# A change to a kernel

A Trainium2 kernel in Tile for eight cores. Each change is traced through the code before it is run; then its result is given, and at the end why.

## The inputs

From the reference program:

~~~python
D_MODEL = 1024
BATCH = 1
SEQ = 512
DEPTH = 2
D_MIX = D_MODEL
D_RNN = D_MIX // 2
RNN_HEADS = 8
RNN_BLOCK = D_RNN // RNN_HEADS
CONV_WIDTH = 4
CONV_PAD = (2, 1)
LRU_C = 8.0
GLA_HEADS = 4
GLA_DV_TOTAL = D_MIX - D_RNN
GLA_DK_TOTAL = GLA_DV_TOTAL // 2
GLA_DV = GLA_DV_TOTAL // GLA_HEADS
GLA_DK = GLA_DK_TOTAL // GLA_HEADS
GLA_RANK = 16
GLA_TAU = 16.0
GLA_CHUNK = 64
D_FF = ((8 * D_MODEL + 2) // 3 + 255) // 256 * 256
D_IN = 2 * D_RNN + 2 * GLA_DK_TOTAL + 2 * GLA_DV_TOTAL + 2 * GLA_RANK
RMS_EPS = 1e-6
kernel_name = 'hymba_rglru_gla_encoder'
_drawn_inputs = setup_float32
def setup_float32(seed: int = 0) -> dict:
    key = jax.random.key(0)
    ks = jax.random.split(key, 24)
    L = DEPTH
    def nrm(k, shape, scale):
        return jax.random.normal(k, shape, jnp.float32) * scale
    def gain(k, shape):
        return 1.0 + nrm(k, shape, 0.02)
    u = jax.random.uniform(ks[10], (L, 2, D_RNN), jnp.float32, minval=0.9, maxval=0.999)
    a = u ** (1.0 / LRU_C)
    lam = jnp.log(a) - jnp.log1p(-a)
    return {
        'x': nrm(ks[0], (BATCH, SEQ, D_MODEL), 1.0),
        'mix_norm_pre': gain(ks[1], (L, D_MODEL)),
        'mix_norm_post': gain(ks[2], (L, D_MODEL)),
        'w_in': nrm(ks[3], (L, D_MODEL, D_IN), D_MODEL ** -0.5),
        'conv_w': nrm(ks[4], (L, CONV_WIDTH, D_RNN), CONV_WIDTH ** -0.5),
        'conv_b': nrm(ks[5], (L, D_RNN), 0.01),
        'lru_w_a': nrm(ks[6], (L, 2, RNN_HEADS, RNN_BLOCK, RNN_BLOCK), RNN_BLOCK ** -0.5),
        'lru_b_a': nrm(ks[7], (L, 2, D_RNN), 0.01),
        'lru_w_x': nrm(ks[8], (L, 2, RNN_HEADS, RNN_BLOCK, RNN_BLOCK), RNN_BLOCK ** -0.5),
        'lru_b_x': nrm(ks[9], (L, 2, D_RNN), 0.01),
        'lru_lambda': lam,
        'rnn_out_norm': gain(ks[11], (L, D_RNN)),
        'gla_w_gate': nrm(ks[12], (L, 2, GLA_RANK, GLA_DK_TOTAL), GLA_RANK ** -0.5),
        'gla_b_gate': nrm(ks[13], (L, 2, GLA_DK_TOTAL), 0.1),
        'gla_out_norm': gain(ks[14], (L, GLA_DV)),
        'w_out': nrm(ks[15], (L, D_MIX, D_MODEL), D_MIX ** -0.5),
        'ffn_norm_pre': gain(ks[16], (L, D_MODEL)),
        'ffn_norm_post': gain(ks[17], (L, D_MODEL)),
        'w_ffn_gate': nrm(ks[18], (L, D_MODEL, D_FF), D_MODEL ** -0.5),
        'w_ffn_up': nrm(ks[19], (L, D_MODEL, D_FF), D_MODEL ** -0.5),
        'w_ffn_down': nrm(ks[20], (L, D_FF, D_MODEL), D_FF ** -0.5),
    }
def setup_float32(seed=0):
    import zlib
    import numpy as np
    out = dict(_drawn_inputs(seed))
    spreads = {}
    factors = {'lru_b_a': 28.504,
     'lru_b_x': 8.0,
     'rnn_out_norm': 8.666,
     'gla_out_norm': 14.314,
     'ffn_norm_post': 3.333}
    for name, (base, spread) in spreads.items():
        noise = np.random.default_rng([zlib.crc32(name.encode()), seed]).standard_normal(out[name].shape)
        drawn = base * np.exp(spread * noise) if base else spread * noise
        out[name] = __import__('jax').numpy.asarray(drawn.astype(out[name].dtype))
    for name, factor in factors.items():
        out[name] = (out[name] * factor).astype(out[name].dtype)
    return out
def setup_inputs():
    return {k: jnp.asarray(v).astype(jnp.bfloat16) for k, v in setup_float32(0).items()}
~~~

## The kernel

This version passes the check below.

~~~python
import numpy as np
import ml_dtypes
import concourse.bass as bass
from concourse import mybir
BF = mybir.dt.bfloat16
F32 = mybir.dt.float32
ACT = mybir.ActivationFunctionType
ALU = mybir.AluOpType
ET = mybir.EngineType
G8 = [list(range(8))]
ALL = ("core_a", "core_b", "hbm")
HEAD = ("core_a", "core_b")
L = 2
EPS = 1e-6
FF = 352
FFC = [(0, 128), (128, 128), (256, 96)]
KMAP = [h * 4 + c for c in range(4) for h in range(2)]
HALF = [slice(0, 64), slice(64, 128)]
FULL = slice(0, 128)
LNEXP = "natural_log_exp_and_others"
def input_shard_spec():
    return {
        "x": (None, ALL, None),
        "conv_w": (None, None, ALL),
        "conv_b": (None, ALL),
        "lru_w_a": (None, None, ALL, None, None),
        "lru_b_a": (None, None, ALL),
        "lru_w_x": (None, None, ALL, None, None),
        "lru_b_x": (None, None, ALL),
        "lru_lambda": (None, None, ALL),
        "gla_w_gate": (None, None, None, HEAD),
        "gla_b_gate": (None, None, HEAD),
        "w_ffn_gate": (None, None, ALL),
        "w_ffn_up": (None, None, ALL),
        "w_ffn_down": (None, ALL, None),
    }
def _consts():
    p = np.arange(128)
    ident = np.eye(128)
    same = p[:, None] // 64 == p[None, :] // 64
    pair = (same & (p[:, None] % 32 == p[None, :] % 32)).astype(float)
    trif = (same & (p[:, None] <= p[None, :])).astype(float)
    trib = (same & (p[:, None] >= p[None, :])).astype(float)
    top = np.zeros((128, 64)); top[:64] = np.eye(64)
    bot = np.zeros((128, 64)); bot[64:] = np.eye(64)
    onr = np.zeros((128, 64)); onr[:64] = 1
    ong = np.zeros((128, 64)); ong[64:] = 1
    sel = np.zeros((128, 2, 32))
    for t in range(2):
        for i in range(16):
            sel[i::16, t, t * 16 + i] = 1
    return np.concatenate([ident, pair, trif, trib, top, bot, onr, ong, sel.reshape(128, 64)], 1).astype(ml_dtypes.bfloat16)
NCON = 128 * 4 + 64 * 5
def kernel(tc, ins, outs):
    nc = tc.nc
    out = outs[0]
    mm = nc.tensor.matmul
    act = nc.scalar.activation
    V = nc.vector
    P = nc.gpsimd
    def stt(o, in0, scalar, in1, op0, op1, **kw):
        V.scalar_tensor_tensor(out=o, in0=in0, scalar=scalar, in1=in1, op0=op0, op1=op1, **kw)
    def tt(o, a, b, op, eng=None):
        (eng or V).tensor_tensor(out=o, in0=a, in1=b, op=op)
    cdram = nc.inline_tensor(_consts(), name="kconsts")
    with (
        tc.sbuf_pool(name="cst", bufs=1) as cst,
        tc.sbuf_pool(name="wts", bufs=1) as wts,
        tc.sbuf_pool(name="wk", bufs=1) as wk,
        tc.sbuf_pool(name="sm", bufs=2) as sm,
        tc.psum_pool(name="ps", bufs=1) as ps,
    ):
        def bank(i, name, shape=(128, 512), dt=F32):
            return ps.tile(list(shape), dt, name=name, tag=f"b{i}", bufs=1)
        def small(name, shape, dt=F32):
            return ps.tile(list(shape), dt, name=name, tag="sm", bufs=1)
        x32 = cst.tile([128, 512], F32, name="x32")
        xb = cst.tile([128, 512], BF, name="xb")
        con = cst.tile([128, NCON], BF, name="con")
        gT = cst.tile([128, 2, L, 8], BF, name="gT")
        cwb = cst.tile([64, L, 4], BF, name="cwb")
        prm = cst.tile([128, 4, L], BF, name="prm")
        wlr = cst.tile([128, 2, L, 128], BF, name="wlr")
        wgt = cst.tile([33, L, 128], BF, name="wgt")
        gout = cst.tile([128, L], BF, name="gout")
        P.memset(wgt[:], 0.0)
        P.memset(wlr[:], 0.0)
        for a in range(2):
            (nc.sync if a == 0 else nc.scalar).dma_start(out=xb[HALF[a], :], in_=ins["x"][0, a * 32:a * 32 + 32, :].rearrange("r (h c) -> h r c", h=2))
        nc.scalar.dma_start(out=con[:, 0:256], in_=cdram[:, 0:256])
        P.dma_start(out=gT[:, 0], in_=ins["mix_norm_pre"].rearrange("l (k p) -> p l k", p=128))
        pid = nc.sync.partition_id()
        def win_tile(l):
            w = wts.tile([128, 8, 448], BF, name=f"win{l}")
            src = ins["w_in"][l].rearrange("(k p) e -> p k e", p=128)
            h64 = (pid // 2) * 64
            segs = [
                (0, pid * 64, 64), (64, 2528, 64), (128, h64 + 1024, 64), (192, h64 + 1280, 64),
                (384, pid * 64 + 1536, 64), (256, pid * 64 + 512, 64), (320, pid * 64 + 2048, 64),
            ]
            def load(ids):
                for dst, off, n in [segs[i] for i in ids]:
                    sl = src[:, :, off:off + n] if isinstance(off, int) else src[:, :, bass.ds(off, n)]
                    nc.sync.dma_start(out=w[:, :, dst:dst + n], in_=sl)
            return w, load
        win0 = win_tile(0)
        win0[1]([0, 1])
        nc.sync.dma_start(out=cwb[:], in_=ins["conv_w"].rearrange("l k c -> c l k"))
        for d in range(2):
            dd = slice(d * 64, d * 64 + 64)
            nc.sync.dma_start(out=wgt[d * 16:d * 16 + 16, :, dd], in_=ins["gla_w_gate"][:, d].rearrange("l r e -> r l e"))
            nc.sync.dma_start(out=wgt[32:33, :, dd], in_=ins["gla_b_gate"][:, d:d + 1, :].rearrange("l d e -> d l e"))
        for j, key in ((2, "lru_lambda"), (0, "lru_b_a"), (1, "lru_b_x")):
            P.dma_start(out=prm[:, j, :], in_=ins[key].rearrange("l d c -> (d c) l"))
        for d in range(2):
            dd = slice(d * 64, d * 64 + 64)
            P.dma_start(out=prm[dd, 3, :], in_=ins["conv_b"].rearrange("l c -> c l"))
        nc.sync.dma_start(out=con[:, 256:], in_=cdram[:, 256:])
        def load_small():
            for d in range(2):
                dd = slice(d * 64, d * 64 + 64)
                nc.sync.dma_start(out=wlr[dd, 0, :, dd], in_=ins["lru_w_a"][:, d, 0].rearrange("l i j -> i l j"))
                nc.sync.dma_start(out=wlr[dd, 1, :, dd], in_=ins["lru_w_x"][:, d, 0].rearrange("l i j -> i l j"))
        def load_small2():
            for l in range(L):
                nc.sync.dma_start(out=gout[0:64, l:l + 1], in_=ins["rnn_out_norm"][l, bass.ds(pid * 64, 64)].rearrange("(c o) -> c o", o=1))
                nc.sync.dma_start(out=gout[64:128, l:l + 1], in_=ins["gla_out_norm"][l, bass.ds((pid % 2) * 64, 64)].rearrange("(c o) -> c o", o=1))
            nc.sync.dma_start(out=gT[:, 1], in_=ins["ffn_norm_pre"].rearrange("l (k p) -> p l k", p=128))
        def load_gpost(key, l):
            g = wts.tile([128, 512], BF, name=f"{key}{l}")
            for p in range(4):
                h = p % 2
                nc.sync.dma_start(out=g[p * 32:p * 32 + 32, :], in_=ins[key][l, h * 512:(h + 1) * 512].partition_broadcast(32))
            return g
        def load_out(l):
            wo = wts.tile([128, 8, 1024], BF, name=f"wo{l}")
            V.memset(wo[0:1, 0, 0:1], 0.0)
            nc.sync.dma_start(out=wo[0:64, :, :], in_=ins["w_out"][l, 0:512, :].rearrange("(s p) e -> p s e", p=64))
            nc.sync.dma_start(out=wo[64:128, :, :], in_=ins["w_out"][l, 512:1024, :].rearrange("(s p) e -> p s e", p=64))
            return wo, load_gpost("mix_norm_post", l)
        def load_gu(l):
            wgu = []
            for key in ("w_ffn_gate", "w_ffn_up"):
                w = wts.tile([128, 8, FF], BF, name=f"{key}{l}")
                V.memset(w[0:1, 0, 0:1], 0.0)
                nc.sync.dma_start(out=w[:], in_=ins[key][l].rearrange("(k p) e -> p k e", p=128))
                wgu.append(w)
            return wgu
        def load_down(l):
            wd = wts.tile([128, 3, 1024], BF, name=f"wd{l}")
            V.memset(wd[0:1, 0, 0:1], 0.0)
            for c, (o, n) in enumerate(FFC):
                nc.sync.dma_start(out=wd[0:n, c, :], in_=ins["w_ffn_down"][l, o:o + n, :])
            g2 = load_gpost("ffn_norm_post", l)
            return wd, g2
        ident = con[:, 0:128]
        trif = con[:, 256:384]
        trib = con[:, 384:512]
        top = con[:, 512:576]
        bot = con[:, 576:640]
        onr = con[:, 640:704]
        ong = con[:, 704:768]
        selt = con[:, 768:832].rearrange("p (t m) -> p t m", t=2)
        pair32 = cst.tile([128, 128], F32, name="pair32")
        epsD = cst.tile([128, 1], F32, name="epsD")
        scl = cst.tile([128, 1], F32, name="scl")
        xr = cst.tile([64, 515], BF, name="xr")
        lrt = cst.tile([33, 512], BF, name="lrt")
        dz = cst.tile([128, 8], F32, name="dz")
        S = cst.tile([128, 513], BF, name="S")
        vz = cst.tile([128, 4, 2, 64], BF, name="vz")
        scr = cst.tile([128, 512], BF, name="scr")
        V.memset(epsD[:], EPS)
        V.memset(scl[0:64, :], 1.0 / 512)
        V.memset(scl[64:128, :], 1.0 / 128)
        V.memset(scr[:], 0.0)
        V.memset(xr[:, 0:2], 0.0)
        V.memset(xr[:, 514:515], 0.0)
        V.memset(lrt[32:33, :], 1.0)
        V.memset(dz[:], 0.0)
        V.memset(S[:], 0.0)
        V.memset(vz[:], 0.0)
        prm32 = cst.tile([128, L, 5], F32, name="prm32")
        spt = cst.tile([128, L], F32, name="spt")
        cw32 = cst.tile([64, L, 4], F32, name="cw32")
        cwd = cst.tile([64, L, 4, 64], BF, name="cwd")
        gout32 = cst.tile([128, L], F32, name="gout32")
        def warm(n):
            pw = ps.tile([128, 512], F32, name="pw", tag="pw", bufs=1)
            for _ in range(n):
                mm(pw[:], scr[:, 0:128], scr[:], start=True, stop=True)
        def lnexp_rsqrt(o, src, scale, tmp):
            act(tmp, src, ACT.Ln, scale=scale, bias=epsD[:])
            act(o, tmp, ACT.Exp, scale=-0.5)
        def tiny(name, w=1):
            return sm.tile([128, w], F32, name=name, tag=name)
        def new_evs():
            return [wk.tile([128, 2, 8, 64], BF, name=f"ev{c}", tag=f"ev{c}", bufs=2) for c in range(4)]
        def full_rhs(evs):
            return [evs[k // 2][:, k % 2].rearrange("p R r -> p (R r)") for k in range(8)]
        def half_rhs(evs, k, a):
            return evs[k // 2][:, k % 2, :, a * 32:a * 32 + 32]
        def half_cols(ap, a):
            return ap.rearrange("m (R a r) -> m a R r", R=8, a=2)[:, a]
        def scale_rows(ps_, rh):
            n = ps_.stop - ps_.start
            dg = wk.tile([128, n], BF, name=f"dg{ps_.start}_{n}")
            V.tensor_scalar(out=dg[ps_, :], in0=ident[ps_, ps_], scalar1=rh[ps_, :], scalar2=None, op0=ALU.mult)
            return dg
        def send_rows(cc, sem0, l, which, ps_, xn, dg, evs, nwarm=0):
            n = ps_.stop - ps_.start
            na = n // 64
            pt = bank(5, f"pt{n}", [128, 4, n])
            if nwarm:
                warm(nwarm)
            for c in range(4):
                mm(pt[:, c, :], xn[ps_, c * 128:(c + 1) * 128], dg[ps_, :], start=(c == 0), stop=(c == 3))
            sent = []
            for c in range(4):
                mine = wk.tile([128, 2, na * 32], BF, name=f"mine{ps_.start}_{n}_{c}")
                tt(mine[:].rearrange("p h (a r) -> p h a r", a=na), pt[:, c, :].rearrange("p (a h r) -> p h a r", a=na, h=2),
                   gT[:, which, l, :].rearrange("p (h c) -> p c h", h=2)[:, c].unsqueeze(2).unsqueeze(3).broadcast_to([128, 2, na, 32]), ALU.mult)
                r0 = ps_.start // 2
                dst = evs[c][:, :, :, r0:r0 + na * 32]
                sem = cc.sems[sem0 + c]
                sent.append((sem, cc.remote_dma_broadcast_einops(dst, mine[:], remote_sem=sem, repeat="R p k r -> S p k R r"), dst))
            return sent
        def wait_sends(cc, sent):
            for sem, inc, dst in sent:
                cc.wait_inc(sem, inc, acquire=[dst])
        class Residual:
            def __init__(self, g, ssx):
                self.g, self.ssx = g, ssx
                self.st = tiny("st", 9)
                self.mg = wk.tile([128, 512], F32, name="mg")
                self.xn = wk.tile([128, 512], BF, name="xn")
                for key, n in (("r", 1), ("lt", 1), ("lt2", 1), ("t1", 1), ("ssn", 1), ("cd", 2), ("rh", 1)):
                    setattr(self, key, tiny(key, n))
                self.jk = [wk.tile([128, 512], BF, name=f"junk{j}") for j in range(3)]
            def stats(self, p, srcs, last=False):
                st, mg, g, jk = self.st, self.mg, self.g, self.jk
                self.n = n = len(srcs)
                ws = [src.shape[-1] for src in srcs]
                cs = [slice(sum(ws[:i]), sum(ws[:i + 1])) for i in range(n)]
                def acc(j, i):
                    return st[p, 3 * i + j:3 * i + j + 1]
                def ssq(i):
                    act(jk[0][p, cs[i]], srcs[i], ACT.Square, accum_out=acc(0, i))
                def ssg(i):
                    act(jk[1][p, cs[i]], mg[p, cs[i]], ACT.Square, accum_out=acc(1, i))
                def gain(i):
                    tt(mg[p, cs[i]], srcs[i], g[p, cs[i]], ALU.mult)
                def dot(i):
                    stt(jk[2][p, cs[i]], x32[p, cs[i]], 2.0, mg[p, cs[i]], ALU.mult, ALU.mult, accum_out=acc(2, i))
                if last:
                    for i in range(n):
                        ssq(i)
                        gain(i)
                    return
                gain(0)
                ssq(0)
                if n == 3:
                    dot(0)
                    ssg(0)
                for i in range(1, n):
                    gain(i)
                    ssq(i)
                for i in range(1 if n == 3 else 0, n):
                    dot(i)
                    if i < n - 1:
                        ssg(i)
                i = n - 1
                stt(jk[1][p, cs[i]], mg[p, cs[i]], 1.0, mg[p, cs[i]], ALU.mult, ALU.mult, accum_out=acc(1, i))
            def total(self, p, last=False):
                w = 1 if last else 3
                self.pss = small("pss", [128, 3])
                for i in range(self.n):
                    mm(self.pss[p, 0:w], pair32[p, p], self.st[p, 3 * i:3 * i + w], start=(i == 0), stop=(i == self.n - 1))
            def rms(self, p):
                act(self.lt[p], self.pss[p, 0:1], ACT.Ln, bias=epsD[p])
                act(self.r[p], self.lt[p], ACT.Exp, scale=-0.5)
            def finish(self, p):
                V.tensor_copy(self.cd[p], self.pss[p, 1:3])
                stt(self.t1[p], self.cd[p, 0:1], self.r[p], self.cd[p, 1:2], ALU.mult, ALU.add)
            def next_rms(self, p):
                act(self.lt2[p], self.t1[p], ACT.Ln, scale=self.r[p], bias=self.ssx[p])
                act(self.rh[p], self.lt2[p], ACT.Exp, scale=-0.5)
            def carry(self, p):
                stt(self.ssn[p], self.t1[p], self.r[p], self.ssx[p], ALU.mult, ALU.add)
            def write(self, p, c=slice(0, 512)):
                stt(self.xn[p, c], self.mg[p, c], self.r[p], x32[p, c], ALU.mult, ALU.add)
            def update(self):
                stt(x32[:], self.mg[:], self.r[:], x32[:], ALU.mult, ALU.add)
        def proj_in(w, pA, pL, evs, a, ks):
            for k in ks:
                for p_, o, c0 in ((pA, 0, 0), (pL, 64, 64)):
                    dst = p_[o:o + 64, :]
                    if a is None:
                        mm(dst, w[:, KMAP[k], c0:c0 + 64], full_rhs(evs)[k], start=(k == 0), stop=(k == 7))
                    else:
                        mm(half_cols(dst, a), w[:, KMAP[k], c0:c0 + 64], half_rhs(evs, k, a), start=(k == 0), stop=(k == 7))
        def copy_in(pA, pL, a):
            act(half_cols(lrt[0:32, :], a), half_cols(pL[96:128, :], a), ACT.Copy)
            V.tensor_copy(half_cols(xr[:, 2:514], a), half_cols(pA[0:64, :], a))
        def proj_qk(w, pq, c0, evs, a, ks):
            for k in ks:
                for o in (0, 64):
                    mm(half_cols(pq[o:o + 64, :], a), w[:, KMAP[k], c0:c0 + 64], half_rhs(evs, k, a), start=(k == 0), stop=(k == 7))
        with tc.manual_schedule(engines={ET.PE, ET.Activation, ET.DVE, ET.SP, ET.Pool}):
            nc.scalar.preload_act_table_set(LNEXP)
            V.tensor_scalar(out=pair32[:], in0=con[:, 128:256], scalar1=1.0 / 1024, scalar2=None, op0=ALU.mult)
            V.tensor_copy(x32[:], xb[:])
            st0 = tiny("st0")
            jx = wk.tile([128, 512], BF, name="jx")
            act(jx[:], xb[:], ACT.Square, accum_out=st0[:])
            warm(7)
            ps0 = small("pss", [128, 3])
            mm(ps0[:, 0:1], pair32[:], st0[:], start=True, stop=True)
            warm(2)
            ssx = tiny("ssn")
            rh = tiny("rh")
            lnexp_rsqrt(rh[:], ps0[:, 0:1], 1.0, tiny("lt2")[:])
            V.tensor_scalar(out=ssx[:], in0=ps0[:, 0:1], scalar1=EPS, scalar2=None, op0=ALU.add)
            xn = xb
            w, wload = win0
            evs = new_evs()
            for l in range(L):
                if l == 0:
                    nc.scalar.preload_act_table(ACT.Softplus)
                    with tc.collective(replica_groups=G8, shared_outs=[e[:] for e in evs], sems=4) as cc:
                        dg = scale_rows(FULL, rh)
                        wait_sends(cc, send_rows(cc, 0, l, 0, FULL, xn, dg, evs))
                    warm(6)
                    V.memset(wlr[0:1, 0, 0, 0:1], 0.0)
                    V.memset(w[0:1, 0, 128:129], 0.0)
                    load_small()
                    wload([2, 3])
                    wload([4, 5, 6])
                    load_small2()
                    act(spt[:], prm[:, 2, :], ACT.Softplus, scale=-1.0)
                    V.tensor_copy(cw32[:], cwb[:])
                    for ll in range(L):
                        for k in range(4):
                            V.tensor_scalar(out=cwd[:, ll, k, :], in0=con[0:64, 0:64], scalar1=cw32[:, ll, k:k + 1], scalar2=None, op0=ALU.mult)
                    V.tensor_scalar(out=prm32[:, :, 0:2].rearrange("p l j -> p j l"), in0=prm[:, 0:2, :], scalar1=0.5, scalar2=None, op0=ALU.mult)
                    V.tensor_copy(prm32[:, :, 2], prm[:, 3, :])
                    V.tensor_scalar(out=prm32[:, :, 3], in0=spt[:], scalar1=4.0, scalar2=None, op0=ALU.mult)
                    V.tensor_scalar(out=prm32[:, :, 4], in0=spt[:], scalar1=-4.0, scalar2=None, op0=ALU.mult)
                rhs = full_rhs(evs)
                def projk(p, c0, n, ks, o=0):
                    for k in ks:
                        mm(p[o:o + n, :], w[:, KMAP[k], c0:c0 + n], rhs[k], start=(k == 0), stop=(k == 7))
                def dupk(p, c0, ks):
                    for k in ks:
                        for o in (0, 64):
                            mm(p[o:o + 64, :], w[:, KMAP[k], c0:c0 + 64], rhs[k], start=(k == 0), stop=(k == 7))
                if l == 0:
                    pA, pL, pq, pk = bank(2, "pA"), bank(3, "pL"), bank(4, "pq"), bank(1, "pk")
                    proj_in(w, pA, pL, evs, None, range(8))
                else:
                    pA, pL, pq, pk = pre
                    proj_in(w, pA, pL, evs, 1, range(8))
                    update()
                for b in range(min(l, 1), 2):
                    copy_in(pA, pL, b)
                wo, g1 = load_out(l)
                if l:
                    proj_qk(w, pq, 128, evs, 1, range(5))
                pz = bank(0, "pz", [128, 4, 128])
                for t in range(4):
                    mm(pz[:, t, :], lrt[:, t * 128:(t + 1) * 128], wgt[:, l, :], start=True, stop=True)
                spz = wk.tile([128, 4, 128], BF, name="spz")
                act(spz[:], pz[:], ACT.Softplus, scale=-1.0)
                nc.scalar.preload_act_table(ACT.Tanh)
                pcv = bank(5, "pcv")
                for k in range(4):
                    mm(pcv[0:64, :], cwd[:, l, k, :], xr[:, k:k + 512], start=(k == 0), stop=(k == 3))
                    mm(pcv[64:128, :], cwd[:, l, k, :], xr[:, k:k + 512][:, ::-1], start=(k == 0), stop=(k == 3))
                xc = wk.tile([128, 512], BF, name="xc")
                V.tensor_scalar(out=xc[:], in0=pcv[:], scalar1=prm32[:, l, 2:3], scalar2=None, op0=ALU.add)
                pb = bank(0, "pb")
                for t in range(4):
                    ts = slice(t * 128, (t + 1) * 128)
                    mm(pb[0:64, ts], spz[:, t, 0:64], trif, start=True, stop=True)
                    mm(pb[64:128, ts], spz[:, t, 64:128], trib, start=True, stop=True)
                E = wk.tile([128, 512], F32, name="E")
                act(E[:], pb[:], ACT.Exp, scale=-1.0 / 16)
                Ei = wk.tile([128, 512], F32, name="Ei")
                act(Ei[:], pb[:], ACT.Exp, scale=1.0 / 16)
                if l == 0:
                    dupk(pq, 128, range(2))
                else:
                    proj_qk(w, pq, 128, evs, 1, range(5, 8))
                pr = bank(2, "pr")
                mm(pr[:], wlr[:, 0, l, :], xc[:], start=True, stop=True)
                pi = bank(3, "pi")
                mm(pi[:], wlr[:, 1, l, :], xc[:], start=True, stop=True)
                pv = bank(5, "pv", [128, 4, 64])
                for t in range(4):
                    for k in range(8):
                        mm(pv[:, t, :], rhs[k][:, t * 128:(t + 1) * 128], w[:, KMAP[k], 384:448], start=(k == 0), stop=(k == 7))
                if l == 0:
                    dupk(pq, 128, range(2, 8))
                    dupk(pk, 192, range(8))
                else:
                    proj_qk(w, pk, 192, evs, 1, range(8))
                tr = wk.tile([128, 512], F32, name="tr")
                act(tr[:], pr[:], ACT.Tanh, scale=0.5, bias=prm32[:, l, 0:1])
                ti = wk.tile([128, 512], BF, name="ti")
                act(ti[:], pi[:], ACT.Tanh, scale=0.5, bias=prm32[:, l, 1:2])
                a = wk.tile([128, 512], F32, name="a")
                act(a[:], tr[:], ACT.Exp, scale=prm32[:, l, 4:5], bias=prm32[:, l, 4:5])
                T = wk.tile([128, 512], F32, name="T")
                act(T[:], tr[:], ACT.Tanh, scale=prm32[:, l, 3:4], bias=prm32[:, l, 3:4])
                nc.scalar.preload_act_table(ACT.Sqrt)
                Ec = E[:].rearrange("p (n c) -> p n c", c=64)
                V.tensor_copy(dz[0:64, 0:7], Ec[0:64, 0:7, 63])
                V.tensor_copy(dz[64:128, 0:7], Ec[64:128, 7:0:-1, 0])
                d0 = wk.tile([128, 64, 8], F32, name="d0")
                P.tensor_copy(d0[:], dz[:].unsqueeze(1).broadcast_to([128, 64, 8]))
                vs = wk.tile([128, 4, 64], BF, name="vs")
                V.tensor_copy(vs[:], pv[:])
                P.tensor_copy(vz[0:64, :, 0, :], vs[0:64])
                P.tensor_copy(vz[64:128, :, 1, :], vs[64:128])
                qe = wk.tile([128, 512], BF, name="qe")
                stt(qe[:], pq[:], 0.125, E[:], ALU.mult, ALU.mult)
                ug0 = wk.tile([128, 512], BF, name="ug0")
                tt(ug0[:], ti[:], xc[:], ALU.mult, P)
                ug = wk.tile([128, 512], BF, name="ug")
                tt(ug[:], ug0[:], xc[:], ALU.add, P)
                a2 = wk.tile([128, 512], F32, name="a2")
                tt(a2[:], a[:], a[:], ALU.mult)
                q = wk.tile([128, 512], F32, name="q")
                stt(q[:], a2[:], 1.0, T[:], ALU.add, ALU.mult)
                ke = wk.tile([128, 512], BF, name="ke")
                tt(ke[:], pk[:], Ei[:], ALU.mult)
                pC = bank(4, "pC")
                projk(pC, 256, 128, range(4))
                pkt = bank(0, "pkt", [128, 4, 128], BF)
                for t in range(4):
                    nc.tensor.transpose(pkt[:, t, :], ke[:, t * 128:(t + 1) * 128], ident)
                sq = wk.tile([128, 512], F32, name="sq")
                act(sq[:], q[:], ACT.Sqrt)
                ken = wk.tile([128, 4, 128], BF, name="ken")
                act(ken[:], pkt[:], ACT.Copy)
                psc = []
                for d in range(2):
                    dsl = slice(d * 64, d * 64 + 64)
                    p_ = bank(2 + d, f"psc{d}", [128, 4, 128])
                    for t in range(4):
                        ts = slice(t * 128, (t + 1) * 128)
                        mm(p_[:, t, :], ke[dsl, ts], qe[dsl, ts], start=True, stop=True)
                    psc.append(p_)
                projk(pC, 256, 128, range(4, 6))
                if l == 0:
                    V.tensor_copy(gout32[0:64, :], gout[0:64, :])
                    V.tensor_scalar(out=gout32[64:128, :], in0=gout[64:128, :], scalar1=0.5, scalar2=None, op0=ALU.mult)
                u = wk.tile([128, 512], F32, name="u")
                stt(u[:], ug[:], 0.5, sq[:], ALU.mult, ALU.mult)
                hs = wk.tile([128, 512], BF, name="hs")
                V.tensor_tensor_scan(out=hs[:], data0=a[:], data1=u[:], initial=0.0, op0=ALU.mult, op1=ALU.add)
                sc = [wk.tile([128, 4, 128], BF, name=f"sc{d}") for d in range(2)]
                for d, tri in enumerate((trif, trib)):
                    scu = wk.tile([128, 4, 128], BF, name=f"scu{d}")
                    act(scu[:], psc[d][:], ACT.Copy)
                    tt(sc[d][:], scu[:], tri.unsqueeze(1).broadcast_to([128, 4, 128]), ALU.mult, P)
                nc.scalar.preload_act_table(ACT.Gelu_apprx_tanh)
                pu = bank(5, "pu", [128, 64, 8])
                puv = pu[:].rearrange("p v n -> p n v")
                for t in range(4):
                    mm(puv[0:64, 2 * t:2 * t + 2, :], ken[:, t, 0:64], vz[:, t, :, :], start=True, stop=True)
                    mm(puv[64:128, 6 - 2 * t:8 - 2 * t, :], ken[:, t, 64:128], vz[:, t, ::-1, :], start=True, stop=True)
                V.tensor_tensor_scan(out=S[:, 1:513], data0=pu[:].rearrange("p v n -> p (v n)"), data1=d0[:].rearrange("p v n -> p (v n)"),
                                     initial=0.0, op0=ALU.add, op1=ALU.mult)
                projk(pC, 256, 128, range(6, 8))
                Sa = wk.tile([128, 8, 64], BF, name="Sa")
                Sv = S[:, 0:512].rearrange("p (v n) -> p n v", n=8)
                V.tensor_copy(Sa[0:64], Sv[0:64])
                V.tensor_copy(Sa[64:128], Sv[64:128, ::-1])
                G1 = wk.tile([64, 512], F32, name="G1")
                act(G1[:], pC[0:64, :], ACT.Gelu_apprx_tanh)
                tg = wk.tile([128, 512], BF, name="tg")
                act(tg[64:128, :], pC[64:128, :], ACT.Tanh, scale=0.5)
                pg = wk.tile([128, 512], BF, name="pg")
                act(pg[64:128, :], pC[64:128, :], ACT.Copy, scale=gout32[64:128, l:l + 1])
                G2 = wk.tile([128, 512], BF, name="G2")
                pY = bank(0, "pY")
                mm(pY[0:64, :], top, hs[:], start=True, stop=False)
                mm(pY[0:64, :], bot, hs[:, ::-1], start=False, stop=True)
                pO = bank(1, "pO")
                for d in range(2):
                    for t in range(4):
                        ts = slice(t * 128, (t + 1) * 128)
                        mm(pO[64:128, ts], vs[:, t, :], sc[d][:, t, :], start=(d == 0 and t == 0), stop=False)
                warm(2)
                for n in range(8):
                    ns = slice(n * 64, n * 64 + 64)
                    mm(pO[64:128, ns], Sa[:, n, :], qe[:, ns], start=False, stop=(n == 7))
                payA = wk.tile([128, 8, 64], BF, name="payA")
                payB = wk.tile([128, 8, 64], BF, name="payB")
                recA = wk.tile([128, 8, 64], BF, name="recA")
                recB = wk.tile([128, 8, 64], BF, name="recB")
                v8 = lambda ap: ap.rearrange("p (s r) -> p s r", s=8)
                with tc.collective(replica_groups=G8, shared_outs=[recA[:], recB[:]], sems=2) as cc:
                    tt(payA[0:64], v8(pY[0:64, :]), v8(G1[:]), ALU.mult)
                    V.scalar_tensor_tensor(out=G2[64:128, :], in0=tg[64:128, :], scalar=1.0, in1=pg[64:128, :], op0=ALU.add, op1=ALU.mult)
                    act(payA[64:128], v8(pO[64:128, :]), ACT.Copy)
                    i0 = cc.remote_dma_broadcast_einops(recA[:], payA[:], remote_sem=cc.sems[0], rearrange="R p S f -> S p R f")
                    act(payB[0:64], payA[0:64], ACT.Copy, scale=gout32[0:64, l:l + 1])
                    nc.scalar.preload_act_table_set(LNEXP)
                    tt(payB[64:128], payA[64:128], v8(G2[64:128, :]), ALU.mult)
                    i1 = cc.remote_dma_broadcast_einops(recB[:], payB[:], remote_sem=cc.sems[1], rearrange="R p S f -> S p R f")
                    cc.wait_inc(cc.sems[0], i0, acquire=[recA[:]])
                    cc.wait_inc(cc.sems[1], i1, acquire=[recB[:]])
                wgu = load_gu(l)
                warm(5)
                sqy = wk.tile([128, 8, 64], BF, name="sqy")
                tt(sqy[:], recA[:], recA[:], ALU.mult)
                psb = small("psb", [128, 4, 64])
                for s in range(8):
                    mm(psb[0:64], onr, sqy[:, s, :].unsqueeze(1).broadcast_to([128, 4, 64]), start=(s == 0), stop=(s == 7))
                    if s < 2:
                        mm(psb[64:128], ong, sqy[:, s::2, :], start=(s == 0), stop=(s == 1))
                lnv = wk.tile([128, 4, 64], F32, name="lnv")
                act(lnv[:], psb[:], ACT.Ln, scale=scl[:], bias=epsD[:])
                rsc = wk.tile([128, 4, 64], BF, name="rsc")
                act(rsc[:], lnv[:], ACT.Exp, scale=-0.5)
                yb = wk.tile([128, 4, 2, 64], BF, name="yb")
                tt(yb[:], recB[:].rearrange("p (h e) r -> p h e r", e=2), rsc[:].unsqueeze(2).broadcast_to([128, 4, 2, 64]), ALU.mult)
                warm(4)
                pm = []
                for j, (o, n) in enumerate(((0, 256), (256, 128), (384, 128))):
                    p_ = bank(j, f"pm{j}", [128, n])
                    for s in range(8):
                        for p in range(4):
                            a, h = p // 2, p % 2
                            mm(p_[p * 32:p * 32 + 32, :], yb[:, s // 2, s % 2, a * 32:a * 32 + 32], wo[:, s, h * 512 + o:h * 512 + o + n], start=(s == 0), stop=(s == 7))
                    pm.append(p_)
                R = Residual(g1, ssx)
                R.stats(FULL, [p_[:] for p_ in pm])
                warm(4)
                R.total(FULL)
                R.rms(FULL)
                R.finish(FULL)
                R.next_rms(FULL)
                R.write(FULL)
                dg = scale_rows(FULL, R.rh)
                ssx = R.ssn
                nc.scalar.preload_act_table(ACT.Silu)
                evf = new_evs()
                with tc.collective(replica_groups=G8, shared_outs=[e[:] for e in evf], sems=4) as cc:
                    wait_sends(cc, send_rows(cc, 0, l, 1, FULL, R.xn, dg, evf, nwarm=8))
                warm(8)
                R.carry(FULL)
                R.update()
                wd, g2 = load_down(l)
                if l < L - 1:
                    w, wload = win_tile(l + 1)
                    V.memset(w[0:1, 0, 0:1], 0.0)
                    wload(range(7))
                pf = {}
                def gateup(a, c, ks, js=(0, 1)):
                    o, n = FFC[c]
                    for j in js:
                        if ks[0] == 0:
                            pf[c, j] = bank(2 * c + j, f"pf{j}", [128, 256])
                        for k in ks:
                            mm(pf[c, j][0:n, :], wgu[j][:, KMAP[k], o:o + n], half_rhs(evf, k, a), start=(k == 0), stop=(k == 7))
                acts, sils = {}, {}
                def silu(a, c):
                    n = FFC[c][1]
                    sils[c] = wk.tile([128, 256], BF, name="sil", tag="sil", bufs=2)
                    act(sils[c][0:n, :], pf[c, 0][0:n, :], ACT.Silu)
                def glu(a, c):
                    n = FFC[c][1]
                    sil = sils[c]
                    ac = wk.tile([128, 2, 8, 16], BF, name=f"act{a}{c}")
                    tt(ac[0:n].rearrange("p t R i -> p R t i"), pf[c, 1][0:n, :].rearrange("p (R t i) -> p R t i", R=8, t=2),
                       sil[0:n, :].rearrange("p (R t i) -> p R t i", R=8, t=2), ALU.mult)
                    acts[a, c] = ac
                def down(p_, a, t, j, cs):
                    for c in cs:
                        n = FFC[c][1]
                        mm(p_[:], acts[a, c][0:n, t].rearrange("p R i -> p (R i)"),
                           wd[0:n, c, :].rearrange("p (h j e) -> p h j e", h=2, j=2)[:, :, j, :], start=(c == 0), stop=(c == 2))
                def evac(o, p_, eng):
                    if eng == 0:
                        V.tensor_copy(o, p_[:])
                    else:
                        act(o, p_[:], ACT.Copy)
                def rowsum(pfs, a, j, t, fr):
                    for h in range(2):
                        p = a * 64 + h * 32
                        mm(pfs[j][p:p + 32, :], selt[:, t, :], fr[:, h * 256:(h + 1) * 256], start=(t == 0), stop=(t == 1))
                last = l == L - 1
                partA = wk.tile([128, 2, 2, 512], BF, name="partA")
                frA = wk.tile([128, 2, 2, 512], BF, name="frA")
                partB = [wk.tile([128, n, 512], BF, name=f"partB{i}") for i, n in enumerate((2, 1, 1))]
                frB = [wk.tile([128, n, 512], BF, name=f"frB{i}") for i, n in enumerate((2, 1, 1))]
                if last:
                    xall = wk.tile([128, 8, 512], BF, name="xall")
                    outs_ = [xall[:]]
                else:
                    evs = new_evs()
                    outs_ = [e[:] for e in evs]
                RS = "R (S i) t c -> S (R i) t c"
                for k0 in (0, 2):
                    for c in range(3):
                        gateup(0, c, range(k0, k0 + 2))
                for c in range(3):
                    gateup(0, c, range(4, 8))
                    silu(0, c)
                    glu(0, c)
                R = Residual(g2, ssx)
                with tc.collective(replica_groups=G8, shared_outs=[frA[:]] + [f[:] for f in frB] + outs_, sems=7 if last else 12) as cc:
                    pds = [bank(i, "pd") for i in range(4)]
                    for i in range(4):
                        down(pds[i], 0, i % 2, i // 2, (0, 1))
                    for i in range(4):
                        down(pds[i], 0, i % 2, i // 2, (2,))
                    for i in range(4):
                        evac(partA[:, i // 2, i % 2, :], pds[i], i % 2)
                    incA = cc.remote_dma_broadcast_einops(frA[:].rearrange("p j t c -> p (j t) c"), partA[:].rearrange("p j t c -> p (j t) c"), remote_sem=cc.sems[0], rearrange=RS)
                    for c in range(2):
                        gateup(1, c, range(8))
                        silu(1, c)
                        glu(1, c)
                    cc.wait_inc(cc.sems[0], incA, acquire=[frA[:]])
                    pfs = [bank(j, f"pfs{j}", [128, 256]) for j in range(2)]
                    A, B = HALF
                    for j in range(2):
                        for t in range(2):
                            rowsum(pfs, 0, j, t, frA[:, j, t, :])
                    gateup(1, 2, range(8), (0,))
                    R.stats(A, [p_[A, :] for p_ in pfs], last)
                    silu(1, 2)
                    nc.scalar.preload_act_table_set(LNEXP)
                    gateup(1, 2, range(8), (1,))
                    R.total(A, last)
                    glu(1, 2)
                    R.rms(A)
                    if not last:
                        R.finish(A)
                    pd = [bank(2 + t, "pd") for t in range(2)]
                    for t in range(2):
                        down(pd[t], 1, t, 0, (0, 1))
                    for t in range(2):
                        down(pd[t], 1, t, 0, (2,))
                    for t in range(2):
                        evac(partB[0][:, t, :], pd[t], t)
                    if not last:
                        R.next_rms(A)
                        R.write(A)
                    incB = [cc.remote_dma_broadcast_einops(frB[0][:], partB[0][:], remote_sem=cc.sems[1], rearrange=RS)]
                    for t in range(2):
                        pd = bank(4 if t == 0 else 2, "pd")
                        down(pd, 1, t, 1, range(3))
                        evac(partB[1 + t][:, 0, :], pd, t)
                        incB.append(cc.remote_dma_broadcast_einops(frB[1 + t][:], partB[1 + t][:], remote_sem=cc.sems[2 + t], rearrange=RS))
                    if last:
                        R.write(A)
                        sentA = cc.remote_dma_broadcast_einops(xall[A], R.xn[A, :], remote_sem=cc.sems[4], repeat="R p f -> S p R f")
                    else:
                        sentA = send_rows(cc, 4, l + 1, 0, A, R.xn, scale_rows(A, R.rh), evs)
                        R.carry(A)
                    for i in range(3):
                        cc.wait_inc(cc.sems[1 + i], incB[i], acquire=[frB[i][:]])
                    warm(4 if last else 8)
                    pfs = [bank(j, f"pfs{j}", [128, 256]) for j in range(2)]
                    for t in range(2):
                        rowsum(pfs, 1, 0, t, frB[0][:, t, :])
                    for t in range(2):
                        rowsum(pfs, 1, 1, t, frB[1 + t][:, 0, :])
                    R.stats(B, [p_[B, :] for p_ in pfs], last)
                    if not last:
                        wait_sends(cc, sentA)
                        pA, pL, pq = bank(2, "pA"), bank(3, "pL"), bank(4, "pq")
                        proj_in(w, pA, pL, evs, 0, range(8))
                    R.total(B, last)
                    R.rms(B)
                    if last:
                        sentB = []
                        for i in range(2):
                            cs = slice(i * 256, i * 256 + 256)
                            R.write(B, cs)
                            sentB.append(cc.remote_dma_broadcast_einops(xall[B, :, cs], R.xn[B, cs], remote_sem=cc.sems[5 + i], repeat="R p f -> S p R f"))
                        cc.wait_inc(cc.sems[4], sentA, acquire=[xall[A]])
                        for i in range(2):
                            cc.wait_inc(cc.sems[5 + i], sentB[i], acquire=[xall[B, :, i * 256:i * 256 + 256]])
                    else:
                        R.finish(B)
                        R.next_rms(B)
                        R.write(B)
                        nc.scalar.preload_act_table(ACT.Softplus)
                        proj_qk(w, pq, 128, evs, 0, range(8))
                        sentB = send_rows(cc, 8, l + 1, 0, B, R.xn, scale_rows(B, R.rh), evs)
                        copy_in(pA, pL, 0)
                        R.carry(B)
                        pk = bank(1, "pk")
                        proj_qk(w, pk, 192, evs, 0, range(8))
                        pre = pA, pL, pq, pk
                        wait_sends(cc, sentB)
                        ssx = R.ssn
                        update = R.update
            for a, i in ((0, 0), (0, 1), (1, 0), (1, 1)):
                for h in range(2):
                    p, o = a * 64 + h * 32, i * 256
                    (nc.sync if h == 0 or a == 0 else nc.scalar).dma_start(
                        out=out[0].rearrange("(R a r) c -> a r R c", R=8, a=2)[a, :, :, h * 512 + o:h * 512 + o + 256], in_=xall[p:p + 32, :, o:o + 256])
~~~

## The check

Each version is built for the chip and then run in the instruction-level simulator with its race detector on. The run must end, and the outputs must be finite and agree with the reference within bounds. A version can fail by a data race, a semaphore race, a deadlock, NaN or inf, wrong values, a read of memory that it has not written, or a refusal by the build. The simulator fills memory that was never written with NaN and refuses most reads of bytes that still belong to an earlier tile. Tile gives a tile its slot at its first write; tiles of one tag take their slots in the order in which the code first writes them, while other ready work may be reordered; a deadlock over slots is found when the kernel is built.

## Change 1, to the kernel above

~~~diff
--- before.py
+++ after.py
@@ -404,7 +404,7 @@
                     dupk(pk, 192, range(8))
                 else:
                     proj_qk(w, pk, 192, evs, 1, range(8))
-                tr = wk.tile([128, 512], F32, name="tr")
+                tr = pr
                 act(tr[:], pr[:], ACT.Tanh, scale=0.5, bias=prm32[:, l, 0:1])
                 ti = wk.tile([128, 512], BF, name="ti")
                 act(ti[:], pi[:], ACT.Tanh, scale=0.5, bias=prm32[:, l, 1:2])
@@ -420,18 +420,21 @@
                 P.tensor_copy(d0[:], dz[:].unsqueeze(1).broadcast_to([128, 64, 8]))
                 vs = wk.tile([128, 4, 64], BF, name="vs")
                 V.tensor_copy(vs[:], pv[:])
+                qe = wk.tile([128, 512], BF, name="qe")
+                if l:
+                    stt(qe[:], pq[:], 0.125, E[:], ALU.mult, ALU.mult)
+                ug0 = wk.tile([128, 512], BF, name="ug0")
+                tt(ug0[:], ti[:], xc[:], ALU.mult, P)
                 P.tensor_copy(vz[0:64, :, 0, :], vs[0:64])
                 P.tensor_copy(vz[64:128, :, 1, :], vs[64:128])
-                qe = wk.tile([128, 512], BF, name="qe")
-                stt(qe[:], pq[:], 0.125, E[:], ALU.mult, ALU.mult)
-                ug0 = wk.tile([128, 512], BF, name="ug0")
-                tt(ug0[:], ti[:], xc[:], ALU.mult, P)
                 ug = wk.tile([128, 512], BF, name="ug")
                 tt(ug[:], ug0[:], xc[:], ALU.add, P)
                 a2 = wk.tile([128, 512], F32, name="a2")
                 tt(a2[:], a[:], a[:], ALU.mult)
                 q = wk.tile([128, 512], F32, name="q")
                 stt(q[:], a2[:], 1.0, T[:], ALU.add, ALU.mult)
+                if l == 0:
+                    stt(qe[:], pq[:], 0.125, E[:], ALU.mult, ALU.mult)
                 ke = wk.tile([128, 512], BF, name="ke")
                 tt(ke[:], pk[:], Ei[:], ALU.mult)
                 pC = bank(4, "pC")
@@ -439,8 +442,8 @@
                 pkt = bank(0, "pkt", [128, 4, 128], BF)
                 for t in range(4):
                     nc.tensor.transpose(pkt[:, t, :], ke[:, t * 128:(t + 1) * 128], ident)
-                sq = wk.tile([128, 512], F32, name="sq")
-                act(sq[:], q[:], ACT.Sqrt)
+                sq = wk.tile([128, 512], BF, name="sq")
+                act(sq[:], q[:], ACT.Sqrt, scale=0.25)
                 ken = wk.tile([128, 4, 128], BF, name="ken")
                 act(ken[:], pkt[:], ACT.Copy)
                 psc = []
@@ -455,8 +458,8 @@
                 if l == 0:
                     V.tensor_copy(gout32[0:64, :], gout[0:64, :])
                     V.tensor_scalar(out=gout32[64:128, :], in0=gout[64:128, :], scalar1=0.5, scalar2=None, op0=ALU.mult)
-                u = wk.tile([128, 512], F32, name="u")
-                stt(u[:], ug[:], 0.5, sq[:], ALU.mult, ALU.mult)
+                u = wk.tile([128, 512], BF, name="u")
+                tt(u[:], ug[:], sq[:], ALU.mult)
                 hs = wk.tile([128, 512], BF, name="hs")
                 V.tensor_tensor_scan(out=hs[:], data0=a[:], data1=u[:], initial=0.0, op0=ALU.mult, op1=ALU.add)
                 sc = [wk.tile([128, 4, 128], BF, name=f"sc{d}") for d in range(2)]
@@ -473,29 +476,28 @@
                 V.tensor_tensor_scan(out=S[:, 1:513], data0=pu[:].rearrange("p v n -> p (v n)"), data1=d0[:].rearrange("p v n -> p (v n)"),
                                      initial=0.0, op0=ALU.add, op1=ALU.mult)
                 projk(pC, 256, 128, range(6, 8))
-                Sa = wk.tile([128, 8, 64], BF, name="Sa")
-                Sv = S[:, 0:512].rearrange("p (v n) -> p n v", n=8)
-                V.tensor_copy(Sa[0:64], Sv[0:64])
-                V.tensor_copy(Sa[64:128], Sv[64:128, ::-1])
                 G1 = wk.tile([64, 512], F32, name="G1")
                 act(G1[:], pC[0:64, :], ACT.Gelu_apprx_tanh)
                 tg = wk.tile([128, 512], BF, name="tg")
                 act(tg[64:128, :], pC[64:128, :], ACT.Tanh, scale=0.5)
                 pg = wk.tile([128, 512], BF, name="pg")
-                act(pg[64:128, :], pC[64:128, :], ACT.Copy, scale=gout32[64:128, l:l + 1])
+                V.tensor_scalar(out=pg[64:128, :], in0=pC[64:128, :], scalar1=gout32[64:128, l:l + 1], scalar2=None, op0=ALU.mult)
                 G2 = wk.tile([128, 512], BF, name="G2")
                 pY = bank(0, "pY")
                 mm(pY[0:64, :], top, hs[:], start=True, stop=False)
                 mm(pY[0:64, :], bot, hs[:, ::-1], start=False, stop=True)
                 pO = bank(1, "pO")
-                for d in range(2):
+                def intra(d):
                     for t in range(4):
                         ts = slice(t * 128, (t + 1) * 128)
-                        mm(pO[64:128, ts], vs[:, t, :], sc[d][:, t, :], start=(d == 0 and t == 0), stop=False)
-                warm(2)
+                        mm(pO[64:128, ts], vs[:, t, :], sc[d][:, t, :], start=(d == 0 and t == 0), stop=(d == 1 and t == 3))
+                intra(0)
+                Sv = S[:, 0:512].rearrange("p (v n) -> p n v", n=8)
                 for n in range(8):
                     ns = slice(n * 64, n * 64 + 64)
-                    mm(pO[64:128, ns], Sa[:, n, :], qe[:, ns], start=False, stop=(n == 7))
+                    mm(pO[64:128, ns], Sv[0:64, n], qe[0:64, ns], start=False, stop=False)
+                    mm(pO[64:128, ns], Sv[64:128, 7 - n], qe[64:128, ns], start=False, stop=False)
+                intra(1)
                 payA = wk.tile([128, 8, 64], BF, name="payA")
                 payB = wk.tile([128, 8, 64], BF, name="payB")
                 recA = wk.tile([128, 8, 64], BF, name="recA")
@@ -517,16 +519,22 @@
                 sqy = wk.tile([128, 8, 64], BF, name="sqy")
                 tt(sqy[:], recA[:], recA[:], ALU.mult)
                 psb = small("psb", [128, 4, 64])
+                for s in range(2):
+                    mm(psb[64:128], ong, sqy[:, s::2, :], start=(s == 0), stop=(s == 1))
                 for s in range(8):
-                    mm(psb[0:64], onr, sqy[:, s, :].unsqueeze(1).broadcast_to([128, 4, 64]), start=(s == 0), stop=(s == 7))
-                    if s < 2:
-                        mm(psb[64:128], ong, sqy[:, s::2, :], start=(s == 0), stop=(s == 1))
+                    mm(psb[0:64, 0, :], onr, sqy[:, s, :], start=(s == 0), stop=(s == 7))
                 lnv = wk.tile([128, 4, 64], F32, name="lnv")
-                act(lnv[:], psb[:], ACT.Ln, scale=scl[:], bias=epsD[:])
                 rsc = wk.tile([128, 4, 64], BF, name="rsc")
-                act(rsc[:], lnv[:], ACT.Exp, scale=-0.5)
+                parts = ((slice(64, 128), slice(0, 4)), (slice(0, 64), slice(0, 1)))
+                for p, n in parts:
+                    act(lnv[p, n], psb[p, n], ACT.Ln, scale=scl[p], bias=epsD[p])
+                for p, n in parts:
+                    act(rsc[p, n], lnv[p, n], ACT.Exp, scale=-0.5)
                 yb = wk.tile([128, 4, 2, 64], BF, name="yb")
-                tt(yb[:], recB[:].rearrange("p (h e) r -> p h e r", e=2), rsc[:].unsqueeze(2).broadcast_to([128, 4, 2, 64]), ALU.mult)
+                for hh in (slice(0, 2), slice(2, 4)):
+                    for p, n in parts:
+                        sc_ = rsc[p, hh] if n.stop == 4 else rsc[p, n].broadcast_to([64, 2, 64])
+                        tt(yb[p, hh], recB[p].rearrange("p (h e) r -> p h e r", e=2)[:, hh], sc_.unsqueeze(2).broadcast_to([64, 2, 2, 64]), ALU.mult)
                 warm(4)
                 pm = []
                 for j, (o, n) in enumerate(((0, 256), (256, 128), (384, 128))):
@@ -538,7 +546,7 @@
                     pm.append(p_)
                 R = Residual(g1, ssx)
                 R.stats(FULL, [p_[:] for p_ in pm])
-                warm(4)
+                warm(2)
                 R.total(FULL)
                 R.rms(FULL)
                 R.finish(FULL)
~~~

### Trace

1. The diff in order.
   - (a) `tr = pr`: the Tanh writes PSUM bank 2 in place.
   - (b) `qe` and `ug0` move ahead of the `vz` copies. `qe` (reads `pq`, bank 4) runs early for l=1, and after `q` for l=0.
   - (c) `sq` becomes BF16 with `scale=0.25`. `u` becomes BF16 through `tt`.
   - (d) `Sa` goes. `pg` moves to the vector engine. `pO` (bank 1) takes `intra(0)`, sixteen K=64 matmuls reading `S` directly, then `intra(1)`. `warm(2)` goes.
   - (e) `psb` (tag `sm`): the `ong` group comes first, then `onr` into `psb[0:64, 0, :]`. `lnv`, `rsc` and `yb` are computed in parts.
   - (f) `warm(4)` becomes `warm(2)`.

2. Place (a): who reads the bytes of `pr` after the in-place write? `act(tr[:], pr[:], ACT.Tanh, ...)` reads and writes the same [128, 512] F32 elements, 2048 bytes, one bank. `a` and `T` then read `tr` on the same engine. The PSUM page of the Trainium skill lets ScalarE read and write PSUM with 4-byte dtypes, and this write is F32. The next owner of tag `b2` is `psc0`, first written after `T` in program order, so its slot comes once `a` and `T` are done. Could that wait close a circle? `T` needs `tr` and `prm32`; `tr` needs the `pr` matmul, issued well before `psc0`. Nothing in the chain depends on `psc0`. The tile tracker owes the write-to-read waits inside the bank because `tr` is the same tile object. Closed.

3. Place (b), l=0. Vector order is `dz`, `vs`, `a2`, `q`, `qe`, `ke`. `qe` needs `pq`, complete after `dupk(pq, 128, range(2, 8))`, and `E`. `q` needs `T`. The tensor queue reaches `projk(pC, ...)` on bank 4 only after `qe` has released `pq`. `qe` waits on nothing that the tensor queue issues after `pC`. For l=1 the vector order is `dz`, `vs`, `qe`, `a2`, `q`, `ke`, as before. `qe` is allocated by name and written once per layer under either branch. Its readers, `psc` and `pO`, come later.

4. Pool order is `d0`, `ug0`, `vz`, `vz`, `ug`. `ug0` needs `ti` and `xc`, both SBUF, as the gpsimd engine requires. `ug` reads `ug0` on the same partitions. `vz` needs `vs`, which is no later than before. No wait runs backwards.

5. Place (c): is the factor kept? Before, u = 0.5·ug·sqrt(q). Now sqrt(0.25·q) = 0.5·sqrt(q), multiplied by `ug`. Equal. Is q still non-negative? It is (a²+1)·T with T = tanh of a non-negative argument. The new BF16 rounding of `sq` and `u` is relative, about 2^-9 each; `ug` and `hs` are BF16 already. The recurrence still reads `a` in F32. The scan's data1 changes to BF16, and the vector page says stream inputs convert to fp32. The output dtype of the scan is unchanged, so no new accumulation type appears.

6. Place (d), indices. The old `Sa[64:128]` was `Sv[64:128, ::-1]`, so `Sa[64:128, n]` = `Sv[64:128, 7-n]`. At n=0 the new pair reads `Sv[0:64, 0]` and `Sv[64:128, 7]`; at n=3, 3 and 4; at n=7, 7 and 0. The K=128 product splits into two K=64 products, both halves against `qe` on matching partitions. Each `Sv` slice is [64, 64] with element step 8, last byte inside `S[:, 0:512]`. Column 0 comes from `V.memset(S[:], 0.0)`, the rest from the scan. The next layer's scan into `S` is ordered after these reads by the tile tracker.

7. Accumulation flags. `start` is true only at d=0, t=0. It clears the bits of bank 1 on quadrants 2 and 3. `intra(0)` at t=0..3 then writes all 512 columns, setting every bit. The sixteen state matmuls and `intra(1)` add. The last has `stop` at d=1, t=3. Same sum, other order.

8. Do the K=64 pairs collide? `Sv[0:64, n]` uses row tile 0 and `Sv[64:128, 7 - n]` row tile 64, and both write `pO[64:128, ns]`. The skill's PSUM page warns that different row tiles writing one bank × quadrant at the same time raise a collision, and software must order them. Between the two stands only queue order on one engine. The accumulation is into the same addresses, so the risk is physical. Against it, TensorE matmuls are said to start and complete in program order, and the sum is right in that order. Whether the detector pairs two writes of one queue by row tile is not printed. This remains the one unclosed point.

9. `pg` on the vector engine reads `pC[64:128]` while the scalar engine reads `pC` for `G1` and `tg`. Same bank, same tile: the tracker serializes the two engines. `tg` needs `projk(..., range(6, 8))`, issued earlier. `gout32` is written by the same vector queue at l=0, before `pg`. Output BF16 goes to SBUF: legal.

10. Place (e). `ong` writes `psb[64:128]` (quadrants 2, 3), all four h. `onr` starts on quadrants 0, 1 only, so neither start clears the other's bits. `psb[0:64, 0, :]` gets all eight s. The reads are `psb[64:128, 0:4]` and `psb[0:64, 0:1]`, exactly what was written. `lnv` and `rsc` use the same parts. For `yb`, the upper half takes `rsc[p, hh]`, [64, 2, 64]; the lower broadcasts [64, 1, 64] to [64, 2, 64], correct because the four old columns were equal. The two `hh` slices cover h=0..3 on both halves, so `yb` is whole before `pm` reads it.

11. Place (f) and the removed `warm(2)` only write `pw`, which nobody reads; no wait goes with them.

12. Weighing: sums, scalings, reversals, slots and engine orders all close. The riskiest access is the alternating row-tile accumulation into `pO`. The line that carries it is the single tensor queue issuing `mm(pO[64:128, ns], ...)` in order, with matmuls completing in that order. A bank-conflict report there is the main way to fail; a pass is expected by a modest margin.

Verdict before the run: it passes the check (chance of passing: 60 in 100).

### Result

The version failed with a data race.

~~~text
concourse.bass_interp.WorkerRaceCondition: Worker process crashed during simulation: 1 (exit code 1), 2 (exit code 1), 3 (exit code 1), 4 (exit code 1), 5 (exit code 1), 6 (exit code 1), 7 (exit code 1), 8 (exit code 1)
Worker 1 raised bass_rust.PsumBankConflict: PSUM bank conflict (core 0): PE WRITE(pO_484) and the earlier PE WRITE(pO_484) both use PSUM bank 6, partitions 64-95, and nothing orders them: the earlier instruction is PE instruction #313 and engine PE is only synchronized with PE instructions through #295. PSUM collision: two Tensor Engine matmuls from different row tiles (stationary operands at SBUF partitions 0 and 64, tiling mode 64x64) write the same PSUM bank quadrant (partitions 64-127 and 64-127) without ordering. The PE array runs different row tiles of one tiling mode concurrently; on tr [cut]
Prior Instruction I-489 :  PE Matmult out=[dt.float32@pO_484_set+32768:[[512, 64], [1, 64]]] in=[dt.bfloat16@qe_407_set:[[512, 64], [1, 64]], dt.bfloat16@S_146_set:[[513, 64], [8, 64]]] start_tensor_calc=False stop_tensor_calc=False tile_size=(64, 64) tile_position=(0, 64) ldweights=False  layer=timed_kernel
Current Instruction I-490 :  PE Matmult out=[dt.float32@pO_484_set+32768:[[512, 64], [1, 64]]] in=[dt.bfloat16@qe_407_set+32768:[[512, 64], [1, 64]], dt.bfloat16@S_146_set+32839:[[513, 64], [8, 64]]] start_tensor_calc=False stop_tensor_calc=False tile_size=(64, 64) tile_position=(64, 64) ldweights=False  layer=timed_kernel
Prior Instruction Traceback:
File "kernel.py", line 498, in kernel
mm(pO[64:128, ns], Sv[0:64, n], qe[0:64, ns], start=False, stop=False)
Current Instruction Traceback:
File "kernel.py", line 499, in tile_own
~~~

## Trying a fix

Step 8 located it: I-489 (`Sv[0:64, n]`) and I-490 (`Sv[64:128, 7 - n]`) use row tiles 0 and 64 on `pO_484`, bank 6, at n=0. Queue order does not order row tiles; one K=128 product through `Sa` removes the pair, whereas splitting banks would require another sum.

~~~diff
--- before.py
+++ after.py
@@ -477,4 +477,8 @@
                                      initial=0.0, op0=ALU.add, op1=ALU.mult)
                 projk(pC, 256, 128, range(6, 8))
+                Sa = wk.tile([128, 8, 64], BF, name="Sa")
+                Sv = S[:, 0:512].rearrange("p (v n) -> p n v", n=8)
+                V.tensor_copy(Sa[0:64], Sv[0:64])
+                V.tensor_copy(Sa[64:128], Sv[64:128, ::-1])
                 G1 = wk.tile([64, 512], F32, name="G1")
                 act(G1[:], pC[0:64, :], ACT.Gelu_apprx_tanh)
@@ -493,9 +497,7 @@
                         mm(pO[64:128, ts], vs[:, t, :], sc[d][:, t, :], start=(d == 0 and t == 0), stop=(d == 1 and t == 3))
                 intra(0)
-                Sv = S[:, 0:512].rearrange("p (v n) -> p n v", n=8)
                 for n in range(8):
                     ns = slice(n * 64, n * 64 + 64)
-                    mm(pO[64:128, ns], Sv[0:64, n], qe[0:64, ns], start=False, stop=False)
-                    mm(pO[64:128, ns], Sv[64:128, 7 - n], qe[64:128, ns], start=False, stop=False)
+                    mm(pO[64:128, ns], Sa[:, n, :], qe[:, ns], start=False, stop=False)
                 intra(1)
                 payA = wk.tile([128, 8, 64], BF, name="payA")
~~~

Every write of `pO` now has K=128, so no two row tiles meet in its bank. `intra(0)` still sets all columns before the eight state products and `intra(1)` add. `Sa` returns with the shape it had in the passing kernel, and `sq` and `u` are smaller, so space fits. What remains is a fault hidden later in the run: the partial `psb` reads, `pg` on the vector engine, or BF16 rounding of `u`. None looks wrong. Chance of passing: 88 in 100.

The patched version passed the check.

The run confirms that the race is gone and that the rest of the change passes within the bounds; the patched version was not run on a chip. The patch cures the fault: each state product is again one matmul over 128 partitions. It gives up one part of the change, the direct reads of `S`, and takes back both `Sa` copies, while `intra(0)` still runs before the state products and `intra(1)` after them.

## Why change 1 failed

The rule that decides is on the Trainium skill's PSUM page: different row tiles must not write one bank and quadrant at the same time, and software must order them. The kernel before the change was protected by `Sa[:, n, :]`, a stationary operand over all 128 partitions. A chip would be harmed: that page measured error 1004 for such writes at four or more fp32 columns, and here there are 64.

The trace in hindsight. Step 8 found the very pair and called the risk physical, but left it open on one counter-argument: "TensorE matmuls are said to start and complete in program order". That treats an order of starts and completions as if it kept two writes apart. Matmuls on different row tiles run concurrently, so their PSUM writes can overlap all the same.

Step 8 itself quoted the warning that software must order them. It then looked for a rule of the detector, though the hardware rule already decided the case.

Step 8 also dwelt on "the same addresses". The unit is bank × quadrant, so `Sv[64:128, 7 - n]` followed by the next pair's `Sv[0:64, n]` conflicts as well, on disjoint columns.

Step 12 repeated the error by naming the single queue as the line that carries the access. Its claim that "engine orders all close" is also false, since the order of these two writes was the point step 8 had left unclosed. Step 6's index arithmetic holds, but it treated the K=128 split as only a matter of values.

To carry over. When a change puts matmuls on different row tiles, as it does when it splits a 128-partition contraction in two, check that no two from different row tiles of one tiling mode write the same PSUM bank and quadrant without a wait or an explicit drain; queue order on the tensor engine does not separate different row tiles of one tiling mode.
